# A change to a kernel

A Trainium2 kernel in Tile for eight cores. Each change is traced through the code before it is run; then its result is given, and at the end why.

## The inputs

From the reference program:

~~~python
D_MODEL = 2048
BATCH = 1
SEQ = 256
DEPTH = 1
CTX_LEN = 256
GRID_W = 64
MLA_HEADS = 8
QK_NOPE_DIM = 128
QK_ROPE_DIM = 64
V_HEAD_DIM = 128
Q_LORA_RANK = 512
KV_LORA_RANK = 256
MLA_WIDTH = MLA_HEADS * V_HEAD_DIM
ATTN_SCALE = (QK_NOPE_DIM + QK_ROPE_DIM) ** -0.5
ROPE_BASE = 10000.0
Q_BLOCK = 128
CONV_WIDTH = D_MODEL - MLA_WIDTH
CONV_K = 3
Q_END = Q_LORA_RANK
KV_END = Q_END + KV_LORA_RANK
KR_END = KV_END + QK_ROPE_DIM
IN_COLS = KR_END + 3 * CONV_WIDTH
N_EXPERTS = 32
N_EXPERT_GROUPS = 4
TOPK_GROUPS = 2
TOP_K = 4
EXPERT_FF = 256
SHARED_FF = 512
ROUTED_SCALE = 2.5
N_MOD = 6
NORM_EPS = 1e-6
kernel_name = "hybrid_mla_shortconv_moe_dit_block"
_drawn_inputs = setup_float32
def setup_float32(seed: int = 0) -> dict:
    key = jax.random.key(0)
    ks = jax.random.split(key, 26)
    f32 = jnp.float32
    def nrm(k, shape, s):
        return jax.random.normal(k, shape, f32) * s
    def gain(k, shape):
        return 1.0 + 0.02 * jax.random.normal(k, shape, f32)
    d = D_MODEL
    return {
        "x": nrm(ks[0], (BATCH, SEQ, d), 1.0),
        "c": nrm(ks[1], (BATCH, d), 1.0),
        "ctx": nrm(ks[2], (BATCH, CTX_LEN, d), 1.0),
        "c_ctx": nrm(ks[3], (d,), 1.0),
        "w_mod": nrm(ks[4], (DEPTH, d, N_MOD * d), 0.5 * d ** -0.5),
        "b_mod": nrm(ks[5], (DEPTH, N_MOD * d), 0.02),
        "attn_norm": gain(ks[6], (DEPTH, d)),
        "w_in": nrm(ks[7], (DEPTH, d, IN_COLS), d ** -0.5),
        "q_a_norm": gain(ks[8], (DEPTH, Q_LORA_RANK)),
        "w_q_b": nrm(ks[9], (DEPTH, Q_LORA_RANK, MLA_HEADS * (QK_NOPE_DIM + QK_ROPE_DIM)), Q_LORA_RANK ** -0.5),
        "kv_a_norm": gain(ks[10], (DEPTH, KV_LORA_RANK)),
        "w_kv_b": nrm(ks[11], (DEPTH, KV_LORA_RANK, MLA_HEADS * (QK_NOPE_DIM + V_HEAD_DIM)), KV_LORA_RANK ** -0.5),
        "conv_w": nrm(ks[12], (DEPTH, CONV_K, CONV_WIDTH), CONV_K ** -0.5),
        "o_norm_mla": gain(ks[13], (DEPTH, MLA_WIDTH)),
        "o_norm_conv": gain(ks[14], (DEPTH, CONV_WIDTH)),
        "w_out": nrm(ks[15], (DEPTH, d, d), d ** -0.5),
        "ffn_norm": gain(ks[16], (DEPTH, d)),
        "w_router": nrm(ks[17], (DEPTH, d, N_EXPERTS), d ** -0.5),
        "router_bias": nrm(ks[18], (DEPTH, N_EXPERTS), 0.01),
        "w_exp_gate": nrm(ks[19], (DEPTH, N_EXPERTS, d, EXPERT_FF), d ** -0.5),
        "w_exp_up": nrm(ks[20], (DEPTH, N_EXPERTS, d, EXPERT_FF), d ** -0.5),
        "w_exp_down": nrm(ks[21], (DEPTH, N_EXPERTS, EXPERT_FF, d), EXPERT_FF ** -0.5),
        "w_sh_gate": nrm(ks[22], (DEPTH, d, SHARED_FF), d ** -0.5),
        "w_sh_up": nrm(ks[23], (DEPTH, d, SHARED_FF), d ** -0.5),
        "w_sh_down": nrm(ks[24], (DEPTH, SHARED_FF, d), SHARED_FF ** -0.5),
        "final_norm": gain(ks[25], (d,)),
    }
def setup_float32(seed=0):
    import zlib
    import numpy as np
    out = dict(_drawn_inputs(seed))
    spreads = {}
    factors = {'attn_norm': 3.251,
     'q_a_norm': 7.341,
     'o_norm_mla': 3.425,
     'o_norm_conv': 3.056,
     'final_norm': 2.717}
    for name, (base, spread) in spreads.items():
        noise = np.random.default_rng([zlib.crc32(name.encode()), seed]).standard_normal(out[name].shape)
        drawn = base * np.exp(spread * noise) if base else spread * noise
        out[name] = __import__('jax').numpy.asarray(drawn.astype(out[name].dtype))
    for name, factor in factors.items():
        out[name] = (out[name] * factor).astype(out[name].dtype)
    return out
def setup_inputs():
    return {k: jnp.asarray(v).astype(jnp.bfloat16) for k, v in setup_float32(0).items()}
~~~

## The kernel

This version passes the check below. Parts that the changes do not touch are left out, as marked.

~~~python
import numpy as np
import ml_dtypes
from concourse import mybir
import concourse.bass as bass
CORES = ("core_a", "core_b", "hbm")
BF = mybir.dt.bfloat16
HF = mybir.dt.float16
F32 = mybir.dt.float32
ALU = mybir.AluOpType
AF = mybir.ActivationFunctionType
AX = mybir.AxisListType
GROUPS = [list(range(8))]
EPS = 1e-6
ATTN_SCALE = 192.0 ** -0.5
def input_shard_spec():
    return {
        "x": (None, None, CORES),
        "ctx": (None, None, CORES),
        "attn_norm": (None, CORES),
        "ffn_norm": (None, CORES),
        "o_norm_mla": (None, CORES),
        "o_norm_conv": (None, CORES),
# ... lines 23 to 34 left out
CAP = 128
def _const_bf16():
    i = np.arange(128)
    ident = np.eye(128)
    fold = (i[:, None] % 64 == i[None, :] % 64).astype(np.float64)
    blk = (i[:, None] // 8 == i[None, :] // 8).astype(np.float64)
    sel = (i[:, None] == i[None, :] % 8).astype(np.float64)
    ones = np.ones((128, 128))
    tri = (i[:, None] < i[None, :]).astype(np.float64)
    iota = np.broadcast_to(np.arange(CAP), (128, CAP))
    return np.concatenate([ident, fold, blk, sel, ones, tri, iota], axis=1).astype(ml_dtypes.bfloat16)
def _rope_table():
    t = np.arange(256)
    inv = 10000.0 ** (-np.arange(16) / 16.0)
    row = (t // 64)[None, :] * inv[:, None]
    col = (t % 64)[None, :] * inv[:, None]
    ang = np.concatenate([row, row, col, col], axis=0)
    out = np.zeros((128, 512), np.float16)
    out[0:64, 0:256] = 1.0
    out[0:64, 256:512] = np.cos(ang)
    out[64:128, 256:512] = np.sin(ang)
    return out
def kernel(tc, ins, outs):
    nc = tc.nc
    V, S, G, T = nc.vector, nc.scalar, nc.gpsimd, nc.tensor
# ... lines 60 to 62 left out
    sync_dep = mybir.DependencyInfo(mybir.DependencyClass.Sync, mybir.DependencyReason.DATA)
    with (
        tc.sbuf_pool(name="sb", bufs=1) as sb,
        tc.sbuf_pool(name="wring", bufs=12) as wr_pool,
        tc.psum_pool(name="ps", bufs=8) as pp,
    ):
        def bank(name, dt=F32):
            return pp.tile([128, 512 if dt == F32 else 1024], dt, tag="bank", name=name)
        def wtile(name):
            return wr_pool.tile([128, 4096], BF, tag="W", name=name)
        def load(out, in_, after=None):
            i = nc.sync.dma_start(out=out, in_=in_)
            if after is not None:
                tc.add_manual_dep(i.ins, after.ins.name, sync_dep, reason="load order")
            return i
        sq8 = sb.tile([128, 8, 4], F32, name="sq8")
        mb = sb.tile([128, 5120], HF, name="mb")
        recvm = mb[:, 0:2560].rearrange("p (r f) -> p r f", r=8)
        fullm = mb[:, 2560:5120].rearrange("p (r f) -> p r f", r=8)
        nxa = sb.tile([128, 8, 512], HF, name="nxa")
        oca = sb.tile([128, 8, 130], F32, name="oca")
        oma = sb.tile([128, 8, 130], F32, name="oma")
        gf8 = sb.tile([8, 256], HF, name="gf8")
        rla = sb.tile([128, 8, 66], F32, name="rla")
        rlb = sb.tile([128, 8, 36], F32, name="rlb")
        hz = sb.tile([128, 512], HF, name="hz")
        htk = sb.tile([128, 8, 512], HF, name="htk")
        h2t = mb[:, 0:4096].rearrange("p (k f) -> p k f", k=16)
        zrf = nxa[:].rearrange("p r f -> p (r f)")
        zr = [zrf[:, t * 2048 : t * 2048 + 2048].rearrange("p (r f) -> p r f", r=8) for t in range(2)]
        finf = mb[:, 0:4096].bitcast(BF)
        fin = [finf[:, t * 2048 : t * 2048 + 2048].rearrange("p (r f) -> p r f", r=8) for t in range(2)]
        shared = [
# ... lines 96 to 98 left out
        slot = dict(zip((0, 1, 2, 3, 4, 5, 7, 8, 9, 10, 12, 13, 14, 15, 11), range(15)))
        cx = sb.tile([128, 4, 256], BF, name="cx")
        load(cx[:, 2:4, :], ins["x"][0].rearrange("(t p) d -> p t d", p=128))
        cb = sb.tile([128, 768 + CAP], BF, name="cb")
        S.dma_start(out=cx[:, 0:2, :], in_=ins["ctx"][0].rearrange("(t p) d -> p t d", p=128))
        cv = sb.tile([128, 2, 16], BF, name="cv")
        S.dma_start(out=cv[:, 0, :], in_=ins["c"][0].rearrange("(p k) -> p k", p=128))
        S.dma_start(out=cv[:, 1, :], in_=ins["c_ctx"][:].rearrange("(p k) -> p k", p=128))
        wm_view = ins["w_mod"][0].rearrange("(p k) (j c) -> j p k c", p=128, j=6)
        wmod = {}
        def load_mod(j, after=None):
            wmod[j] = wtile(f"wm{j}")
            load(
                wmod[j][:].rearrange("p (k c) -> p k c", k=16), wm_view[j][:, :, bass.ds(pid * 256, 256)], after
            )
        load_mod(1)
        S.dma_start(out=cb[:], in_=cb_d[:])
        vrow = sb.tile([14, 128], BF, name="vrow")
        vrow2 = sb.tile([13, 128], BF, name="vrow2")
# ... lines 118 to 131 left out
        sel8, ones, tri = cb[0:8, 384:512], cb[:, 512:640], cb[:, 640:768]
        iota = cb[:, 768 : 768 + CAP]
        mhalf = sb.tile([128, 8], F32, name="mhalf")
        V.memset(mhalf[:], -0.5)
        onesh = sb.tile([128, 128], HF, name="onesh")
        V.memset(onesh[:], 1.0)
        def rpow(ap, n):
            G.tensor_tensor(ap, ap, mhalf[:, 0:n], ALU.pow)
        def mean_eps(out, in_, n):
            V.tensor_scalar(out, in_, 1.0 / n, EPS, ALU.mult, ALU.add)
        with tc.collective(replica_groups=GROUPS, shared_outs=shared, sems=15) as cc, tc.manual_schedule():
            sems = list(cc.sems)
            def exchange(i, dst, src, **kw):
                inc = cc.remote_dma_broadcast_einops(dst, src, remote_sem=sems[slot[i]], **kw)
                return lambda: cc.wait_inc(sems[slot[i]], inc, acquire=[shared[slot[i]]])
            warmw = sb.tile([128, 512], HF, name="warmw")
            V.memset(warmw[:], 0.0)
            def warm(n, name):
                b = bank(name)
                for _ in range(n):
                    T.matmul(b[:], lhsT=warmw[:, 0:128], rhs=warmw[:], start=True, stop=True)
            warm(15, "warm_a")
            ssq = sb.tile([128, 4], F32, name="ssq")
            junk = sb.tile([128, 256], F32, name="junk")
            junk2 = sb.tile([128, 256], F32, name="junk2")
# ... lines 157 to 162 left out
            wi = sb.tile([128, 2, 832], BF, name="wi", tag="x_wi")
            load(wi[:], ins["w_in"][0][bass.ds(pid * 256, 256), 0:832].rearrange("(j p) c -> p j c", p=128))
            cs = sb.tile([128, 512], HF, name="cs", tag="x_cs")
            wkv = sb.tile([128, 2, 256], BF, name="wkv", tag="x_wkv")
            load(wkv[:], ins["w_kv_b"][0].rearrange("(n p) c -> p n c", p=128))
            wq = sb.tile([128, 4, 192], BF, name="wq", tag="x_wq")
# ... lines 169 to 176 left out
            def load_conv(g, after=None):
                load(wic[g], wc_view[:, :, bass.ds(pid * 128 + (832 + 1024 * g), 128)], after)
            load(cs[:], cs_d[:])
            fn8 = sb.tile([8, 256], BF, name="fn8")
            load(fn8[:], ins["final_norm"][:].rearrange("(q f) -> q f", q=8))
            rb1 = sb.tile([1, 32], BF, name="rb1")
            load(rb1[:], ins["router_bias"][:])
            load_conv(1)
            th = sb.tile([128, 2, 16], F32, name="th")
            S.activation(th[:], cv[:], AF.Exp, scale=-1.0)
            V.tensor_scalar(th[:], th[:], 1.0, None, ALU.add)
            V.reciprocal(th[:], th[:])
            sc = sb.tile([128, 16, 2], HF, name="sc")
            V.tensor_tensor(sc[:].rearrange("p k v -> p v k"), th[:], cv[:], ALU.mult)
            identh = sb.tile([128, 128], HF, name="identh")
            V.tensor_copy(identh[:], ident)
            pv = bank("pv", BF)
            vc = sb.tile([128, 48], F32, name="vc")
            def mod_mm(js, nv, name):
                pm = bank(name)
                for a, j in enumerate(js):
                    wj = wmod[j][:].rearrange("p (k c) -> p k c", k=16)
                    for t in range(2):
                        o = pm[:, (a * 2 + t) * nv : (a * 2 + t) * nv + nv]
                        for k in range(16):
                            T.matmul(
                                o, lhsT=wj[:, k, t * 128 : t * 128 + 128], rhs=sc[:, k, 0:nv],
                                start=(k == 0), stop=(k == 15),
                            )
                return pm
            def mod_out(pm, js, nv, name):
                res = sb.tile([128, len(js), 2, nv], F32, name=name + "s")
                for a, j in enumerate(js):
                    for v in range(nv):
                        V.tensor_tensor(
                            res[:, a, :, v],
                            pm[:, a * 2 * nv : (a + 1) * 2 * nv].rearrange("p (t v) -> p t v", v=nv)[:, :, v],
                            vc[:, 2 * j : 2 * j + 2], ALU.add,
                        )
                return res
            def bcast_cols(dst, col, n):
                for t in range(n):
                    V.tensor_scalar(dst[:, t, :], identh[:], col[:, t : t + 1], None, ALU.mult)
# ... lines 220 to 222 left out
            rx = sb.tile([128, 4], F32, name="rx")
# ... lines 224 to 226 left out
            dgx = sb.tile([128, 4, 128], HF, name="dgx", tag="x_dgx")
# ... lines 228 to 230 left out
            s1 = sb.tile([128, 2, 2], F32, name="s1")
# ... lines 232 to 243 left out
            nx = sb.tile([128, 2, 2, 256], HF, name="nx", tag="x_nx")
# ... lines 245 to 253 left out
            wkr = sb.tile([128, 2, 128], BF, name="wkr")
            def with_rot(dst, src):
                G.tensor_copy(dst[:, :, 0:64], src)
                d4 = dst[:, :, 64:128].rearrange("p n (b h f) -> p n b h f", b=2, h=2)
                s4 = src.rearrange("p n (b h f) -> p n b h f", b=2, h=2)
                for b in range(2):
                    G.tensor_scalar(d4[:, :, b, 0, :], s4[:, :, b, 1, :], -1.0, None, ALU.mult)
                    G.tensor_copy(d4[:, :, b, 1, :], s4[:, :, b, 0, :])
            with_rot(wkr[:], wi[:, :, 768:832])
            pm = sb.tile([128, 2560], HF, name="pm", tag="tD")
# ... lines 264 to 288 left out
            wqs = sb.tile([128, 4, 192], HF, name="wqs", tag="x_wqs")
            for n in range(4):
                V.tensor_scalar(wqs[:, n, :], wq[:, n, :], vc[:, 16 + n : 17 + n], None, ALU.mult)
            wqr = sb.tile([128, 4, 128], HF, name="wqr", tag="x_wqr")
            with_rot(wqr[:], wqs[:, :, 128:192])
            dgc = sb.tile([128, 3, 128], HF, name="dgc")
            bcast_cols(dgc, vc[:, 24:27], 3)
            wkvs = sb.tile([128, 2, 256], HF, name="wkvs", tag="x_wkvs")
# ... lines 297 to 303 left out
            redm = sb.tile([128, 320], HF, name="redm")
# ... lines 305 to 318 left out
            def conv_mm(g, ks=range(16)):
                if ks[0] == 0:
                    conv_bank[g] = bank(f"cv{g}")
                for k in ks:
                    T.matmul(
                        conv_bank[g][:, 0:256], lhsT=wic[g][:, k, :], rhs=nxa[:, k // 2, (k % 2) * 256 : (k % 2) * 256 + 256],
                        start=(k == 0), stop=(k == 15),
                    )
            conv_mm(1)
            gc = sb.tile([128, 256], F32, name="gc", tag="x_dgx")
            u = sb.tile([128, 258], HF, name="u", tag="x_u")
# ... lines 330 to 333 left out
            fsq = sb.tile([128, 2560], BF, name="fsq", tag="tD")
# ... lines 335 to 339 left out
            tk = sb.tile([128, 512], HF, name="tk", tag="x_tk")
# ... lines 341 to 351 left out
            rk = sb.tile([128, 6], F32, name="rk")
# ... lines 353 to 376 left out
            rkb = sb.tile([128, 512], F32, name="rkb", tag="x_rkb")
            S.copy(rkb[:], bk[:])
            kr = sb.tile([128, 512], HF, name="kr", tag="x_kr")
            S.copy(kr[:], bkr[:])
            qr = sb.tile([128, 256], HF, name="qr")
            V.tensor_tensor(qr[:], bq[:, 256:512], cs[:, 256:512], ALU.mult)
            qn = sb.tile([128, 256], HF, name="qn")
            S.copy(qn[:], bq[:, 0:256])
            dgk = sb.tile([128, 4, 128], HF, name="dgk", tag="x_dgk")
# ... lines 386 to 393 left out
            kn = sb.tile([128, 512], HF, name="kn", tag="x_kn")
            V.tensor_tensor(kn[:], brk[:], rkb[:], ALU.mult)
            rqs = sb.tile([128, 2], F32, name="rqs")
# ... lines 397 to 400 left out
            vv = sb.tile([128, 4, 128], HF, name="vv", tag="x_vv")
# ... lines 402 to 404 left out
            for h in range(2):
                m = sb.tile([128, 1], F32, name=f"mx{h}")
                V.tensor_reduce(m[:], bs[h][:], AX.X, ALU.max)
                V.tensor_scalar(m[:], m[:], rqs[:, h : h + 1], -1.0, ALU.mult, ALU.mult)
                p_ = sb.tile([128, 512], HF, name=f"pe{h}")
                s_ = sb.tile([128, 1], F32, name=f"sm{h}")
                S.activation(p_[:], bs[h][:], AF.Exp, bias=m[:], scale=rqs[:, h : h + 1], accum_out=s_[:])
                pe.append(p_)
                sm.append(s_)
            pts = sb.tile([128, 2, 4, 128], HF, name="pts", tag="x_pts")
            bo = bank("bo")
            pt, ds = [], []
            for h in range(2):
                V.reciprocal(sm[h][:], sm[h][:])
                d_ = sb.tile([128, 128], HF, name=f"dgs{h}")
                V.tensor_scalar(d_[:], identh[:], sm[h][:], None, ALU.mult)
                pt.append(bank(f"pt{h}"))
                for k in range(4):
                    T.matmul(
                        pt[h][:, k * 128 : k * 128 + 128], lhsT=pe[h][:, k * 128 : k * 128 + 128], rhs=d_[:],
                        start=True, stop=True,
                    )
                conv_mm(0, range(8 * h, 8 * h + 8))
            V.tensor_copy(pts[:, 0].rearrange("p k q -> p (k q)"), pt[0][:])
            S.copy(pts[:, 1].rearrange("p k q -> p (k q)"), pt[1][:])
            for h in range(2):
                for k in range(4):
# ... lines 432 to 439 left out
            gb = sb.tile([128, 256], F32, name="gb", tag="x_kr")
            S.copy(gb[:], conv_bank[0][:, 0:256])
            def send_heads(i, dst, src, gain, name, sc_):
                pay = sb.tile([128, 130], F32, name=name)
                sq = sb.tile([128, 256], BF, name=name + "q")
                S.activation(sq[:], src, AF.Square, scale=sc_)
                V.tensor_scalar(pay[:, 0:128].bitcast(HF), src, gain, sc_, ALU.mult, ALU.mult)
                b = bank(name + "b")
                for t in range(2):
                    T.matmul(b[:, t : t + 1], lhsT=sq[:, t * 128 : t * 128 + 128], rhs=ones[:, 0:1], start=True, stop=True)
                last = V.tensor_copy(pay[:, 128:130], b[:, 0:2])
                return exchange(i, dst, pay[:], repeat="R p f -> S p R f"), last
            wait5, pay5 = send_heads(5, oma[:], bo[:, 0:256], vc[:, 22:23], "om", 1.0)
            warm(5, "warm_f")
            y = sb.tile([128, 256], F32, name="y", tag="x_wqr")
            V.tensor_tensor(y[:], by[:, 0:256], gb[:], ALU.mult)
            wait4, pay4 = send_heads(4, oca[:], y[:], vc[:, 23:24], "oc", 1.0)
            load_mod(4, pay4)
            wrt = sb.tile([128, 2, 32], BF, name="wrt")
            load(wrt[:], ins["w_router"][0].rearrange("(n p) e -> p n e", p=128), pay4)
            load_mod(3, pay4)
            load(wsg[:, :, 0:64], ins["w_sh_gate"][0].rearrange("(n p) e -> p n e", p=128))
            m2 = mod_out(mod_mm([2], 1, "p2"), [2], 1, "m2")
            gac = sb.tile([128, 2, 128], HF, name="gac")
            for t in range(2):
                V.tensor_copy(gac[:, t, :], m2[:, 0, t, 0:1].to_broadcast([128, 128]))
            pga = bank("pga")
            for t in range(2):
                T.matmul(pga[:, t * 128 : t * 128 + 128], lhsT=gac[:, t, :], rhs=identh[:], start=True, stop=True)
            gab = sb.tile([128, 256], F32, name="gab", tag="x_wkv")
            S.copy(gab[:], pga[:, 0:256])
            def head_rstd(a, n, name):
                o = sb.tile([128, 2], F32, name=name)
                V.tensor_reduce(o[:], a[:, :, 128:130].rearrange("p r t -> p t r"), AX.X, ALU.add)
                mean_eps(o[:], o[:], n)
                rpow(o[:], 2)
                return o
            def out_mm(a, lo, name):
                b = bank(name)
                for t in range(2):
                    for r in range(8):
                        T.matmul(
                            b[:, t * 256 : t * 256 + 256],
                            lhsT=a[:, r, 0:128].bitcast(HF)[:, t * 128 : t * 128 + 128], rhs=wo3[:, lo + r, :],
                            start=(r == 0), stop=(r == 7),
                        )
                return b
            wait5()
            bA = out_mm(oma, 0, "bA")
# ... lines 489 to 492 left out
            hx = sb.tile([128, 2, 256], F32, name="hx", tag="x_wi")
            for t in range(2):
                V.scalar_tensor_tensor(
                    hx[:, t, :], bA[:, t * 256 : t * 256 + 256], rm[:, t : t + 1], gab[:], ALU.mult, ALU.mult
                )
                V.tensor_tensor(hx[:, t, :], hx[:, t, :], cx[:, 2 + t, :], ALU.add)
            bB = out_mm(oca, 8, "bB")
            p4 = mod_mm([4], 1, "p4")
            s2 = sb.tile([128, 2], F32, name="s2")
            hb = sb.tile([128, 2, 256], HF, name="hb", tag="x_kr")
            hy = sb.tile([128, 2, 256], F32, name="hy", tag="x_kn")
            hst = sb.tile([128, 2, 256], HF, name="hst", tag="x_dgk")
            pay8 = sb.tile([128, 66], F32, name="pay8")
            pht = bank("pht")
            warm(3, "warm_h")
            for t in range(2):
                V.scalar_tensor_tensor(
                    hy[:, t, :], bB[:, t * 256 : t * 256 + 256], rc[:, t : t + 1], gab[:], ALU.mult, ALU.mult
                )
                V.tensor_tensor(hb[:, t, :], hx[:, t, :], hy[:, t, :], ALU.add)
                S.activation(junk2[:], hb[:, t, :], AF.Square, accum_out=pay8[:, 64 + t : 65 + t])
                for j in range(2):
                    T.matmul(
                        pht[:, j * 256 + t * 128 : j * 256 + t * 128 + 128], lhsT=hb[:, t, j * 128 : j * 128 + 128],
                        rhs=identh[:], start=True, stop=True,
                    )
            m4 = mod_out(p4, [4], 1, "m4")
            V.scalar_tensor_tensor(s2[:], m4[:, 0, :, 0], 1.0, vc[:, 14:16], ALU.add, ALU.mult)
            V.tensor_scalar(hst[:, 0, :], pht[:, 0:256], s2[:, 0:1], None, ALU.mult)
            S.activation(hst[:, 1, :], pht[:, 256:512], AF.Copy, scale=s2[:, 1:2])
            plg = bank("plg")
            for t in range(2):
# ... lines 525 to 532 left out
            sfc = sb.tile([128, 2, 128], HF, name="sfc", tag="x_vv")
            V.tensor_copy(sfc[:], m3[:, 0, :, 0:1].to_broadcast([128, 2, 128]))
            payb = sb.tile([128, 36], F32, name="payb")
# ... lines 536 to 543 left out
            wait9 = exchange(9, hz[:], hb[:].rearrange("p t f -> p (t f)"), rearrange="R (S a) f -> S (a R) f")
            weg, weu, wed = {}, {}, {}
            def load_expert(e, kinds):
                for d, key, n in kinds:
                    a = wtile(f"{key}{e}")
                    d[e] = a[:].rearrange("p (n c) -> p n c", n=n)
                    load(d[e], ins[key][0, e].rearrange("(n p) c -> p n c", p=128))
            gu_w = ((weg, "w_exp_gate", 16), (weu, "w_exp_up", 16))
            dn_w = ((wed, "w_exp_down", 2),)
            load(wsg[:, :, 64:128], ins["w_sh_up"][0].rearrange("(n p) e -> p n e", p=128), pl8)
            load_mod(5, plb)
            load_expert(0, gu_w)
            warm(7, "warm_i")
            prb = bank("prb")
            T.matmul(prb[:, 0:32], lhsT=cb[0:1, 512:640], rhs=rb1[:], start=True, stop=True)
            rbh = sb.tile([128, 32], F32, name="rbh")
            V.tensor_scalar(rbh[:], prb[:, 0:32], 0.5, None, ALU.add)
            wait8()
            rl = sb.tile([128, 66], F32, name="rl")
            rt = sb.tile([128, 2], F32, name="rt")
            V.tensor_reduce(rl[:, 64:66], rla[:, :, 64:66].rearrange("p r c -> p c r"), AX.X, ALU.add)
            mean_eps(rt[:], rl[:, 64:66], 2048.0)
            rpow(rt[:], 2)
            V.tensor_reduce(rl[:, 0:64], rla[:, :, 0:64].rearrange("p r c -> p c r"), AX.X, ALU.add)
            wait11()
            prc = sb.tile([128, 32], F32, name="prc")
            V.tensor_reduce(prc[:], rlb[:, :, 0:32].rearrange("p r c -> p c r"), AX.X, ALU.add)
            sg = sb.tile([128, 2, 32], F32, name="sg")
            for t in range(2):
                V.scalar_tensor_tensor(
                    sg[:, t, :], rl[:, t * 32 : t * 32 + 32], rt[:, t : t + 1], prc[:], ALU.mult, ALU.add
                )
            S.activation(sg[:], sg[:], AF.Tanh, scale=0.5)
            dgr = sb.tile([128, 2, 128], HF, name="dgr")
            bcast_cols(dgr, rt, 2)
            gs = sb.tile([128, 2, 8], F32, name="gs")
            V.memset(gs[:], -1e30)
            se = sb.tile([128, 2, 32], F32, name="se")
            V.scalar_tensor_tensor(
                se[:], sg[:], 0.5, rbh[:].unsqueeze(1).to_broadcast([128, 2, 32]), ALU.mult, ALU.add
            )
            V.tensor_scalar(sg[:], sg[:], 0.5, 0.5, ALU.mult, ALU.add)
            m8 = sb.tile([128, 8, 8], F32, name="m8")
            for t in range(2):
                for g in range(4):
                    V.max(m8[:, t * 4 + g, :], se[:, t, g * 8 : g * 8 + 8])
            V.tensor_tensor(
                gs[:, :, 0:4], m8[:, :, 0].rearrange("p (t g) -> p t g", t=2),
                m8[:, :, 1].rearrange("p (t g) -> p t g", t=2), ALU.add,
            )
            g8 = sb.tile([128, 2, 8], F32, name="g8")
            k8 = sb.tile([128, 2, 8], F32, name="k8")
            gm = sb.tile([128, 2, 4], F32, name="gm")
            cm = sb.tile([128, 2, 32], F32, name="cm")
            wsum = sb.tile([128, 2], F32, name="wsum")
# ... lines 599 to 601 left out
            V.tensor_tensor(
                se[:].rearrange("p t (g e) -> p (t g) e", g=4), se[:].rearrange("p t (g e) -> p (t g) e", g=4),
                gm[:].rearrange("p t g -> p (t g)").unsqueeze(2).to_broadcast([128, 8, 8]), ALU.add,
            )
            for t in range(2):
# ... lines 607 to 611 left out
            own = sb.tile([128, 2, 4], F32, name="own")
            V.tensor_copy(own[:], cm[:, :, bass.ds(pid * 4, 4)])
            any_ = sb.tile([128, 2], F32, name="any")
            V.tensor_reduce(any_[:], own[:], AX.X, ALU.max)
            msk = sb.tile([128, 2], HF, name="msk")
            V.tensor_scalar(msk[:], any_[:], 0.0, None, ALU.is_gt)
            mskf = sb.tile([128, 2], F32, name="mskf")
            V.tensor_scalar(mskf[:], any_[:], 0.0, None, ALU.is_gt)
            s2f = sb.tile([128, 16], F32, name="s2f")
            sff = sb.tile([128, 16], F32, name="sff")
            S.copy(s2f[:].rearrange("p (r j) -> p r j", r=8), rlb[:, :, 34:36])
            S.copy(sff[:].rearrange("p (r j) -> p r j", r=8), rlb[:, :, 32:34])
            sfh = sb.tile([128, 16], HF, name="sfh")
            G.tensor_copy(sfh[:], sff[:])
# ... lines 626 to 628 left out
            for k in range(16):
                if k % 2 == 0:
                    b = bank(f"h2{k}")
                for t in range(2):
                    lo = t * 256 + (k % 2) * 128
                    T.matmul(
                        b[:, (k % 2) * 256 + t * 128 : (k % 2) * 256 + t * 128 + 128],
                        lhsT=htk[:, k // 2, lo : lo + 128], rhs=dgr[:, t, :], start=True, stop=True,
                    )
                if k % 2:
                    S.copy(h2t[:, k - 1 : k + 1, :].rearrange("p k f -> p (k f)"), b[:])
            pps = bank("pps")
            T.matmul(pps[:, 0:1], lhsT=tri, rhs=msk[:, 0:1], start=True, stop=True)
            T.matmul(pps[:, 1:2], lhsT=tri, rhs=msk[:, 1:2], start=True, stop=False)
            T.matmul(pps[:, 1:2], lhsT=ones, rhs=msk[:, 0:1], start=False, stop=True)
            T.matmul(pps[0:1, 2:3], lhsT=ones[:, 0:1], rhs=msk[:, 0:1], start=True, stop=False)
            T.matmul(pps[0:1, 2:3], lhsT=ones[:, 0:1], rhs=msk[:, 1:2], start=False, stop=True)
            cnt = sb.tile([1, 1], mybir.dt.int32, name="cnt")
            V.tensor_copy(cnt[:], pps[0:1, 2:3])
            mr = sb.tile([128, 2], F32, name="mr")
            V.tensor_tensor(mr[:], msk[:], rt[:], ALU.mult)
            pos = sb.tile([128, 2], F32, name="pos")
            V.tensor_copy(pos[:], pps[:, 0:2])
            pg = sb.tile([128, 2, CAP], HF, name="pg", tag="x_wq")
            pc = sb.tile([128, 2, CAP], HF, name="pc", tag="x_wqs")
            def one_hot(dst, w):
                for t in range(2):
                    V.tensor_scalar(dst[:, t, :], iota, pos[:, t : t + 1], w[:, t : t + 1], ALU.is_equal, ALU.mult)
            one_hot(pg, mr)
            hg = sb.tile([128, 16, CAP], HF, name="hg")
            def gather(dst, sel):
                for k in range(16):
                    b = bank(f"hg{k}")
                    for t in range(2):
                        lo = t * 256 + (k % 2) * 128
                        T.matmul(
                            b[:, 0:CAP], lhsT=htk[:, k // 2, lo : lo + 128], rhs=sel[:, t, :],
                            start=(t == 0), stop=(t == 1),
                        )
                    if k % 2:
                        S.activation(
                            dst[:, k, :], b[:, 0:CAP], AF.Identity, scale=s2f[:, k : k + 1], bias=sff[:, k : k + 1]
                        )
                    else:
                        V.tensor_scalar(
                            dst[:, k, :], b[:, 0:CAP], s2f[:, k : k + 1], sff[:, k : k + 1], ALU.mult, ALU.add
                        )
            gather(hg, pg)
            V.reciprocal(wsum[:], wsum[:])
            ocw = sb.tile([128, 2, 4], HF, name="ocw")
            for t in range(2):
                V.tensor_scalar(ocw[:, t, :], own[:, t, :], wsum[:, t : t + 1], 1.25, ALU.mult, ALU.mult)
            one_hot(pc, mskf)
            cw = sb.tile([128, 4], F32, name="cw")
            p2 = sb.tile([CAP, 256], HF, name="p2")
            atb = sb.tile([128, 2560], HF, name="atb", tag="tD")
            at = atb[:, 0 : 8 * CAP].rearrange("p (e f c) -> p e f c", e=4, f=2)
            at3 = atb[:, 1024:1536].rearrange("p (f c) -> p f c", f=2)
            sha = sb.tile([64, 256], HF, name="sha")
            ae = {}
            tgs = {}
            def half(e, src, w, name):
                b = bank(f"{name}{e}")
                for k in range(16):
                    T.matmul(b[:, 0:256], lhsT=src[:, k, :], rhs=w[e][:, k, :], start=(k == 0), stop=(k == 15))
                return b
            def gate(e, src):
                b = half(e, src, weg, "g")
                tg = sb.tile([CAP, 256], F32, tag="tg", bufs=2, name=f"tg{e}")
                S.activation(tg[:], b[:, 0:256], AF.Tanh, scale=0.5)
                V.scalar_tensor_tensor(tg[:], tg[:], 1.0, b[:, 0:256], ALU.add, ALU.mult)
                tgs[e] = tg
            def up(e, src, w):
                b = half(e, src, weu, "u")
                a = sb.tile([CAP, 256], HF, tag="ae", bufs=2, name=f"ae{e}")
                V.scalar_tensor_tensor(a[:], tgs[e][:], w[:, e : e + 1], b[:, 0:256], ALU.mult, ALU.mult)
                ae[e] = a
            def act_t(e, dst):
                b = bank(f"at{e}", HF)
                for f in range(2):
                    T.transpose(b[:, f * CAP : f * CAP + CAP], ae[e][:, f * 128 : f * 128 + 128], identh[:])
                S.copy(dst[:, e].rearrange("p f c -> p (f c)"), b[:, 0 : 2 * CAP])
            def down_c(e, b, c, src, last):
                for f in range(2):
                    T.matmul(
                        b[:], lhsT=src[:, e, f, :], rhs=wed[e][:, f, c * 512 : c * 512 + 512],
                        start=(e == 0 and f == 0), stop=(e == last and f == 1),
                    )
            def down(e, yb, src):
                for c in range(4):
                    if e == 0:
                        yb[c] = bank(f"ys{c}")
                    down_c(e, yb[c], c, src, 2)
            def slot_prep(sel, cw_, p2_):
                b = bank("cwb")
                for t in range(2):
                    T.matmul(b[:, 0:4], lhsT=sel[:, t, :], rhs=ocw[:, t, :], start=(t == 0), stop=(t == 1))
                V.tensor_copy(cw_, b[:, 0:4])
                b = bank("p2b", HF)
                for t in range(2):
                    T.transpose(b[:, t * 128 : t * 128 + 128], sel[:, t, :], identh[:])
                S.copy(p2_, b[:, 0:256])
            m5 = mod_out(mod_mm([5], 1, "p5"), [5], 1, "m5")
            gfb = sb.tile([128, 2], HF, name="gfb")
            V.tensor_copy(gfb[:], m5[:, 0, :, 0])
            pgf = bank("pgf")
            for t in range(2):
                T.matmul(pgf[0:1, t * 128 : t * 128 + 128], lhsT=gfb[:, t : t + 1], rhs=identh[:], start=True, stop=True)
            gf1 = sb.tile([1, 256], HF, name="gf1")
            lg = V.tensor_copy(gf1[:], pgf[0:1, 0:256])
            wait7 = exchange(7, gf8[:], gf1[:], repeat="R p f -> S (R p) f")
            load(wsd, ins["w_sh_down"][0], lg)
            load_expert(0, dn_w)
            load_expert(1, gu_w)
            load_expert(1, dn_w)
            load_expert(2, gu_w)
            load_expert(2, dn_w)
            load_expert(3, gu_w)
            load_expert(3, dn_w)
            crowd = nc.values_load(
                cnt[0:1, 0:1], engines=(mybir.EngineType.PE, mybir.EngineType.Activation, mybir.EngineType.DVE),
                skip_runtime_bounds_check_because="only compared with a constant, never an address",
            )
            gate(0, hg)
            slot_prep(pc, cw[:], p2[:])
            bsh = bank("bsh")
            for k in range(16):
# ... lines 756 to 759 left out
            shb = sb.tile([128, 1], F32, name="shb")
            V.tensor_copy(shb[:], bsb[:, 0:1])
            shg = sb.tile([128, 256], F32, name="shg", tag="x_rkb")
            S.activation(shg[:], bsh[:, 0:256], AF.Identity, bias=shb[:])
            shu = sb.tile([64, 256], F32, name="shu", tag="x_dgx")
            S.copy(shu[:], shg[64:128, :])
            shs = sb.tile([64, 256], F32, name="shs", tag="x_kn")
            S.activation(shs[:], shg[0:64, :], AF.Tanh, scale=0.5)
            V.scalar_tensor_tensor(shs[:], shs[:], 1.0, shg[0:64, :], ALU.add, ALU.mult)
            V.scalar_tensor_tensor(sha[:], shs[:], 0.5, shu[:], ALU.mult, ALU.mult)
            up(0, hg, cw)
            ysb = {}
            act_t(0, at)
            down(0, ysb, at)
            gate(1, hg)
            up(1, hg, cw)
            act_t(1, at)
            down(1, ysb, at)
            gate(2, hg)
            gfl = sb.tile([128, 512], F32, name="gfl", tag="x_pts")
            wait7()
            wait9()
            pgl = bank("pgl")
            T.matmul(pgl[:, 0:256], lhsT=sel8, rhs=gf8[:], start=True, stop=True)
            T.matmul(pgl[:, 256:512], lhsT=sel8, rhs=fn8[:], start=True, stop=True)
            V.tensor_copy(gfl[:], pgl[:])
            blkf = sb.tile([128, 128], F32, name="blkf")
            V.tensor_copy(blkf[:], blk)
            up(2, hg, cw)
            act_t(2, at)
            down(2, ysb, at)
            ys = sb.tile([CAP, 2048], HF, name="ys")
            for c in range(4):
                (V.tensor_copy if c % 2 else S.copy)(ys[:, c * 512 : c * 512 + 512], ysb[c][:])
            gate(3, hg)
            ys2 = htk[:, 0:4, :].rearrange("p r f -> p (r f)")
            p2b = htk[:, 4, 0:256]
            hg2 = mb[:, 0 : 16 * CAP].rearrange("p (k c) -> p k c", k=16)
            cw2 = sb.tile([128, 4], F32, name="cw2")
            with tc.If(crowd > CAP):
                V.tensor_scalar(pos[:], pos[:], -float(CAP), None, ALU.add)
                one_hot(pg, mr)
                one_hot(pc, mskf)
                gather(hg2, pg)
                slot_prep(pc, cw2[:], p2b)
                tg3 = tgs[3]
                for e in range(4):
                    tgr = sb.tile([CAP, 256], F32, tag="tgr", name=f"tgr{e}")
                    b = half(e, hg2, weg, "gr")
                    S.activation(tgr[:], b[:, 0:256], AF.Tanh, scale=0.5)
                    V.scalar_tensor_tensor(tgr[:], tgr[:], 1.0, b[:, 0:256], ALU.add, ALU.mult)
                    tgs[e] = tgr
                    up(e, hg2, cw2)
                    act_t(e, at)
                tgs[3] = tg3
                for c in range(4):
                    b = bank(f"yr{c}")
                    for e in range(4):
                        down_c(e, b, c, at, 3)
                    (V.tensor_copy if c % 2 else S.copy)(ys2[:, c * 512 : c * 512 + 512], b[:])
            yb = {}
            def scatter(t, cs_):
                for c in cs_:
                    yb[t, c] = bank(f"y{t}{c}")
                    T.matmul(
                        yb[t, c][:], lhsT=sha[:, t * 128 : t * 128 + 128], rhs=wsd[:, c * 512 : c * 512 + 512],
                        start=True, stop=False,
                    )
                for c in cs_:
                    T.matmul(
                        yb[t, c][:], lhsT=p2[:, t * 128 : t * 128 + 128], rhs=ys[:, c * 512 : c * 512 + 512],
                        start=False, stop=False,
                    )
            scatter(0, range(4))
            up(3, hg, cw)
            scatter(1, (0, 1))
            b3 = bank("b3")
            for f in range(2):
                T.matmul(
                    b3[:, f * 256 : f * 256 + 256], lhsT=ae[3][:, f * 128 : f * 128 + 128], rhs=p2[:],
                    start=True, stop=True,
                )
            S.copy(at3.rearrange("p f c -> p (f c)"), b3[:])
            scatter(1, (2, 3))
            with tc.If(crowd > CAP):
                for t in range(2):
                    for c in range(4):
                        T.matmul(
                            yb[t, c][:], lhsT=p2b[:, t * 128 : t * 128 + 128], rhs=ys2[:, c * 512 : c * 512 + 512],
                            start=False, stop=False,
                        )
            yy = sb.tile([128, 2, 8, 256], HF, name="yy")
            wait12 = []
            z = sb.tile([128, 2, 256], F32, name="z", tag="x_nx")
            fsum = sb.tile([128, 2], F32, name="fsum")
            rf = sb.tile([128, 2], F32, name="rf")
            fo = sb.tile([128, 2, 256], BF, name="fo", tag="x_tk")
            def combine(t):
                for c in range(4):
                    for f in range(2):
                        T.matmul(
                            yb[t, c][:], lhsT=at3[:, f, t * 128 : t * 128 + 128],
                            rhs=wed[3][:, f, c * 512 : c * 512 + 512], start=False, stop=(f == 1),
                        )
            def send(t):
                for c in range(4):
                    (V.tensor_copy if c % 2 else S.copy)(
                        yy[:, t, 2 * c : 2 * c + 2, :].rearrange("p q f -> p (q f)"), yb[t, c][:]
                    )
                wait12.append(exchange(12 + t, zr[t], yy[:, t], rearrange="R (S a) q f -> S (a q) R f"))
            wfin, lastf = [], []
            def finish(t):
                wait12[t]()
                bz = bank(f"bz{t}")
                for r in range(8):
                    T.matmul(bz[:, 0:256], lhsT=identh[:], rhs=zr[t][:, r, :], start=(r == 0), stop=(r == 7))
                V.tensor_tensor(z[:, t, :], bz[:, 0:256], gfl[:, 0:256], ALU.mult)
                V.tensor_tensor(z[:, t, :], z[:, t, :], hz[:, t * 256 : t * 256 + 256], ALU.add)
                S.activation(junk2[:], z[:, t, :], AF.Square, accum_out=fsum[:, t : t + 1])
                bn = bank(f"bn{t}")
                T.matmul(bn[:, 0:1], lhsT=blkf[:], rhs=fsum[:, t : t + 1], start=True, stop=True)
                mean_eps(rf[:, t : t + 1], bn[:, 0:1], 2048.0)
                rpow(rf[:, t : t + 1], 1)
                lastf.append(V.scalar_tensor_tensor(
                    fo[:, t, :], z[:, t, :], rf[:, t : t + 1], gfl[:, 256:512], ALU.mult, ALU.mult
                ))
                wfin.append(exchange(14 + t, fin[t], fo[:, t, :], repeat="R p f -> S p R f"))
            for t in range(2):
                combine(t)
                send(t)
            finish(0)
            finish(1)
            for t in range(2):
                wfin[t]()
                o = (nc.sync, S)[t].dma_start(
                    out=outs[0][0, t * 128 : t * 128 + 128, :].rearrange("(s a) (q f) -> (a q) s f", a=16, q=8),
                    in_=fin[t],
                )
                if t == 0:
                    tc.add_manual_dep(o.ins, lastf[1].ins.name, sync_dep, reason="after the last exchange starts")
~~~

## The check

Each version is built for the chip and then run in the instruction-level simulator with its race detector on. The run must end, and the outputs must be finite and agree with the reference within bounds. A version can fail by a data race, a semaphore race, a deadlock, NaN or inf, wrong values, a read of memory that it has not written, or a refusal by the build. The simulator fills memory that was never written with NaN and refuses most reads of bytes that still belong to an earlier tile. Tile gives a tile its slot at its first write; tiles of one tag take their slots in the order in which the code first writes them, while other ready work may be reordered; a deadlock over slots is found when the kernel is built.

## Change 1, to the kernel above

~~~diff
--- before.py
+++ after.py
@@ -66,7 +66,11 @@
         tc.sbuf_pool(name="wring", bufs=12) as wr_pool,
         tc.psum_pool(name="ps", bufs=8) as pp,
     ):
+        few = []
         def bank(name, dt=F32):
+            if few:
+                few.append(few.pop(0))
+                return few[-1] if dt == F32 else few[-1][:].bitcast(dt)
             return pp.tile([128, 512 if dt == F32 else 1024], dt, tag="bank", name=name)
         def wtile(name):
             return wr_pool.tile([128, 4096], BF, tag="W", name=name)
@@ -553,6 +557,7 @@
             load(wsg[:, :, 64:128], ins["w_sh_up"][0].rearrange("(n p) e -> p n e", p=128), pl8)
             load_mod(5, plb)
             load_expert(0, gu_w)
+            load_expert(0, dn_w)
             warm(7, "warm_i")
             prb = bank("prb")
             T.matmul(prb[:, 0:32], lhsT=cb[0:1, 512:640], rhs=rb1[:], start=True, stop=True)
@@ -683,7 +688,6 @@
             p2 = sb.tile([CAP, 256], HF, name="p2")
             atb = sb.tile([128, 2560], HF, name="atb", tag="tD")
             at = atb[:, 0 : 8 * CAP].rearrange("p (e f c) -> p e f c", e=4, f=2)
-            at3 = atb[:, 1024:1536].rearrange("p (f c) -> p f c", f=2)
             sha = sb.tile([64, 256], HF, name="sha")
             ae = {}
             tgs = {}
@@ -718,7 +722,7 @@
                 for c in range(4):
                     if e == 0:
                         yb[c] = bank(f"ys{c}")
-                    down_c(e, yb[c], c, src, 2)
+                    down_c(e, yb[c], c, src, 3)
             def slot_prep(sel, cw_, p2_):
                 b = bank("cwb")
                 for t in range(2):
@@ -738,13 +742,10 @@
             lg = V.tensor_copy(gf1[:], pgf[0:1, 0:256])
             wait7 = exchange(7, gf8[:], gf1[:], repeat="R p f -> S (R p) f")
             load(wsd, ins["w_sh_down"][0], lg)
-            load_expert(0, dn_w)
-            load_expert(1, gu_w)
-            load_expert(1, dn_w)
-            load_expert(2, gu_w)
-            load_expert(2, dn_w)
-            load_expert(3, gu_w)
-            load_expert(3, dn_w)
+            for e in range(1, 4):
+                load_expert(e, gu_w)
+            for e in range(1, 4):
+                load_expert(e, dn_w)
             crowd = nc.values_load(
                 cnt[0:1, 0:1], engines=(mybir.EngineType.PE, mybir.EngineType.Activation, mybir.EngineType.DVE),
                 skip_runtime_bounds_check_because="only compared with a constant, never an address",
@@ -774,7 +775,6 @@
             gate(1, hg)
             up(1, hg, cw)
             act_t(1, at)
-            down(1, ysb, at)
             gate(2, hg)
             gfl = sb.tile([128, 512], F32, name="gfl", tag="x_pts")
             wait7()
@@ -787,67 +787,52 @@
             V.tensor_copy(blkf[:], blk)
             up(2, hg, cw)
             act_t(2, at)
-            down(2, ysb, at)
-            ys = sb.tile([CAP, 2048], HF, name="ys")
-            for c in range(4):
-                (V.tensor_copy if c % 2 else S.copy)(ys[:, c * 512 : c * 512 + 512], ysb[c][:])
             gate(3, hg)
+            up(3, hg, cw)
+            act_t(3, at)
             ys2 = htk[:, 0:4, :].rearrange("p r f -> p (r f)")
             p2b = htk[:, 4, 0:256]
-            hg2 = mb[:, 0 : 16 * CAP].rearrange("p (k c) -> p k c", k=16)
-            cw2 = sb.tile([128, 4], F32, name="cw2")
+            at2 = atb[:, 8 * CAP : 16 * CAP].rearrange("p (e f c) -> p e f c", e=4, f=2)
             with tc.If(crowd > CAP):
+                few.extend([bank(f"few{i}") for i in range(4)])
                 V.tensor_scalar(pos[:], pos[:], -float(CAP), None, ALU.add)
                 one_hot(pg, mr)
                 one_hot(pc, mskf)
-                gather(hg2, pg)
-                slot_prep(pc, cw2[:], p2b)
-                tg3 = tgs[3]
+                gather(hg, pg)
+                slot_prep(pc, cw[:], p2b)
                 for e in range(4):
-                    tgr = sb.tile([CAP, 256], F32, tag="tgr", name=f"tgr{e}")
-                    b = half(e, hg2, weg, "gr")
-                    S.activation(tgr[:], b[:, 0:256], AF.Tanh, scale=0.5)
-                    V.scalar_tensor_tensor(tgr[:], tgr[:], 1.0, b[:, 0:256], ALU.add, ALU.mult)
-                    tgs[e] = tgr
-                    up(e, hg2, cw2)
-                    act_t(e, at)
-                tgs[3] = tg3
+                    gate(e, hg)
+                    up(e, hg, cw)
+                    act_t(e, at2)
                 for c in range(4):
                     b = bank(f"yr{c}")
                     for e in range(4):
-                        down_c(e, b, c, at, 3)
+                        down_c(e, b, c, at2, 3)
                     (V.tensor_copy if c % 2 else S.copy)(ys2[:, c * 512 : c * 512 + 512], b[:])
+                few.clear()
             yb = {}
-            def scatter(t, cs_):
-                for c in cs_:
+            def shared_part(t):
+                for c in range(4):
                     yb[t, c] = bank(f"y{t}{c}")
                     T.matmul(
                         yb[t, c][:], lhsT=sha[:, t * 128 : t * 128 + 128], rhs=wsd[:, c * 512 : c * 512 + 512],
                         start=True, stop=False,
                     )
-                for c in cs_:
-                    T.matmul(
-                        yb[t, c][:], lhsT=p2[:, t * 128 : t * 128 + 128], rhs=ys[:, c * 512 : c * 512 + 512],
-                        start=False, stop=False,
-                    )
-            scatter(0, range(4))
-            up(3, hg, cw)
-            scatter(1, (0, 1))
-            b3 = bank("b3")
-            for f in range(2):
-                T.matmul(
-                    b3[:, f * 256 : f * 256 + 256], lhsT=ae[3][:, f * 128 : f * 128 + 128], rhs=p2[:],
-                    start=True, stop=True,
-                )
-            S.copy(at3.rearrange("p f c -> p (f c)"), b3[:])
-            scatter(1, (2, 3))
-            with tc.If(crowd > CAP):
-                for t in range(2):
+            def scatter_rest(t):
+                with tc.If(crowd > CAP):
                     for c in range(4):
                         T.matmul(
                             yb[t, c][:], lhsT=p2b[:, t * 128 : t * 128 + 128], rhs=ys2[:, c * 512 : c * 512 + 512],
                             start=False, stop=False,
                         )
+            down(1, ysb, at)
+            shared_part(0)
+            scatter_rest(0)
+            down(2, ysb, at)
+            down(3, ysb, at)
+            ys = sb.tile([CAP, 2048], HF, name="ys")
+            for c in range(4):
+                (V.tensor_copy if c % 2 else S.copy)(ys[:, c * 512 : c * 512 + 512], ysb[c][:])
             yy = sb.tile([128, 2, 8, 256], HF, name="yy")
             wait12 = []
             z = sb.tile([128, 2, 256], F32, name="z", tag="x_nx")
@@ -856,11 +841,10 @@
             fo = sb.tile([128, 2, 256], BF, name="fo", tag="x_tk")
             def combine(t):
                 for c in range(4):
-                    for f in range(2):
-                        T.matmul(
-                            yb[t, c][:], lhsT=at3[:, f, t * 128 : t * 128 + 128],
-                            rhs=wed[3][:, f, c * 512 : c * 512 + 512], start=False, stop=(f == 1),
-                        )
+                    T.matmul(
+                        yb[t, c][:], lhsT=p2[:, t * 128 : t * 128 + 128], rhs=ys[:, c * 512 : c * 512 + 512],
+                        start=False, stop=True,
+                    )
             def send(t):
                 for c in range(4):
                     (V.tensor_copy if c % 2 else S.copy)(
@@ -884,9 +868,13 @@
                     fo[:, t, :], z[:, t, :], rf[:, t : t + 1], gfl[:, 256:512], ALU.mult, ALU.mult
                 ))
                 wfin.append(exchange(14 + t, fin[t], fo[:, t, :], repeat="R p f -> S p R f"))
-            for t in range(2):
-                combine(t)
-                send(t)
+            combine(0)
+            shared_part(1)
+            scatter_rest(1)
+            combine(1)
+            send(0)
+            send(1)
+            warm(5, "warm_z")
             finish(0)
             finish(1)
             for t in range(2):
~~~

### Trace

1. The diff, in order.
 - `bank`: when the new list `few` is non-empty, returns one of its tiles in rotation, bitcast for HF.
 - `load_expert(0, dn_w)` moves ahead of `warm_i`; tag W, 12 slots.
 - `at3` goes; `down` ends its groups at e=3.
 - Expert loads: gate/up of 1 to 3, then down of 1 to 3.
 - `down(1)`, `down(2)` move behind the first If; the `ys` copies follow `down(3)`.
 - `up(3)` moves ahead of the If, and `act_t(3, at)` is added there.
 - The If now uses `hg`, `cw`, tags tg and ae, the new `at2`, and four `few` banks.
 - `scatter` gives way to `shared_part`, and the old second If becomes `scatter_rest`, with an If per t.
 - `combine` becomes one matmul per c with `p2` and `ys`; the tail order changes; `warm(5, "warm_z")` is added.

2. Does `few` behave in Python? `few.extend([bank(f"few{i}") for i in range(4)])` builds the list while `few` is still empty, so four real pool tiles result. Call 1: `pop(0)` gives few0, it is appended, and `few[-1]` is few0. Call 2 gives few1, call 4 few3, call 5 few0 again. First writes therefore come in the order 0, 1, 2, 3. `few.clear()` runs at the end of the If body, so `shared_part` gets pool tiles again.

3. Are the bitcast views legal? `few[-1][:].bitcast(dt)` turns [128, 512] of 4 bytes into [128, 1024] of 2 bytes. `act_t` uses columns 0 to 255, and `p2b` the same. A transpose writes its input dtype; both inputs are HF. Runs of 128 two-byte elements start at bytes 0 and 256, so each pair fills an aligned word, as the Trainium skill's PSUM page requires. The next float use of that bank opens with `start=True`, which overwrites. That closes it.

4. PSUM slots, 8 banks. `down(0)` takes four (`ys0` to `ys3`) and holds them until the `ys` copies. Up to the If, g1, u1, at1, g2, pgl, u2, at2, g3, u3, at3 each have a reader printed before the If, and pass through the other four. In the If: 4 + few0..3 = 8. Every `few` tile has its last accessor within the If (the `yr` copies), so all four become free there. `shared_part(0)`: 4 ys + 4 yb[0] = 8. Then `down(2)`, `down(3)` take no new bank, and the copies free ys. `combine(0)` takes none; `shared_part(1)` takes those four. `warm_z` needs one: `send(0)` and `send(1)`, earlier in code, free them. Then bz0, bn0, bz1, bn1. At no point does a first write await a release that lies later in the code.

5. Do open accumulation groups survive? The ys groups open in `down(0)` (`e == 0 and f == 0`) and continue after the If. A `start=True` clears only its own bank, and the few and yb tiles are other live banks. `down(1)` and `down(2)` have start and stop False; `down(3)` with f=1 stops. For yb[t, c]: `shared_part` starts, the conditional matmul adds, `combine` ends. All of the chain's members run on TensorE, whose matmuls complete in program order. The sum is complete either way the condition goes.

6. W ring. New first-write order: wm5, eg0, eu0, ed0, then eg1, eu1, eg2, eu2, eg3, eu3, ed1, ed2, ed3. At ed0's new place, the visible tiles with readers still to come are wm5, eg0, eu0. wm2, wm3, wm4 have already had their `mod_mm`, as far as printed lines show (m3's lies among omitted lines, before `sfc`). At ed3 twelve expert tiles are live, exactly 12 slots, all read in or after the If. Must wm5 be gone? Its `mod_mm([5])` stands before these loads. The earlier version also kept twelve through its If with `wsd` read afterwards, so `wsd` needs no thirteenth slot. The declarations of `wsd` and `wo3` are left out, but neither changes.

7. Does anything the If overwrites still get read?
 - `hg`: read by `up(3)`, before the If; afterwards only inside, after `gather(hg, pg)` has rewritten all 16 columns.
 - `cw`: `up(0..3)` before; rewritten by `slot_prep(pc, cw[:], p2b)` after; not read behind the If.
 - `p2`: not touched inside, since the third argument is `p2b`. `combine` reads the first-round `p2`.
 - `at2`: elements 1024 to 2047 of `atb` (2560 long); `at` is 0 to 1023. So `down(1..3)` after the If read `at` untouched. Had the rerun used `at`, this would have failed.
 - `p2b`, `ys2`: rows 4 and 0 to 3 of `htk`, written after the gather's last read of `htk`; no printed reader of the original `htk` comes later.

8. Does `act_t(3, at)` have its source? `up(3, hg, cw)` just before writes `ae[3]`. It fills `at[:, 3]`, elements 768 to 1023, read by `down(3)`. Tag ae has two buffers: ae3 awaits ae1, read by `act_t(1)`. Inside, ae0 awaits ae2, read by `act_t(2)`. Tag tg likewise: inside, tg0 awaits tg2, whose reader is `up(2)`. `up(e)` reads `tgs[e]`, just set by `gate(e)`.

9. Engines under the conditions. `crowd` is loaded for PE, Activation and DVE. The first If uses V, S and T only; the two small ones only T. No Pool instruction or DMA falls inside. When the branch is skipped, `ys2` is not read either, the condition being the same.

10. Values. Round one: slots 0 to 127 with four experts summed in `ys`, scattered by `p2`. Expert 3 formerly came as ae3ᵀ·p2 times wed[3]; now as at[3] through ys, the same product regrouped. Round two uses `pos` − 128. Rounding to HF of a four-expert sum instead of three is small. Does the shared part count once? `shared_part(t)` is called once for each t.

11. Remote side. `zr` lies in `nxa`, `fin` in `mb`. `mb`'s last local readers were the `h2t` matmuls for `bsh` and, formerly, `hg2`; the latter is gone. A peer writes `fin[0]` only after its `wait12[0]`, which needs this core's `send(0)`; that reads yb[0], produced by PE after the `bsh` matmuls in program order. Exchanges 12, 13, 14, 15 keep their order, with `slot` and the waits unchanged.

12. `warm_z` reads `warmw`, set by its memset, with its own untagged slot. It writes a fresh bank that nobody reads, like the earlier warms. New SBUF tiles: none; `cw2` and the 1024-byte `tgr` tag disappear.

13. Weighing. The riskiest new access is the set of four `few` banks beside four open `ys` banks; `few.clear()` and the `yr` copies inside the If free them before `shared_part(0)`. The overwriting of `atb` is closed by `at2`'s range. What remains uncertain is the builder's handling of a bitcast PSUM view and the omitted ring users. The forecast is that it passes.

Verdict before the run: it passes the check (chance of passing: 83 in 100).

### Result

The version passed the check.

## Why change 1 passed

A near version deadlocked:

~~~text
concourse.bass_interp.DeadlockException: Deadlock detected!
Tile hg0_1370 (needed by I-1364, BassTileConditionalBlock from kernel.py::792) is waiting for a slot of tag 'bank' of pool 'ps' (bufs=8); only 4 of that tag's slots are held (by ys0_1214, ys1_1217, ys2_1220, ys3_1223), but this control-flow block can't start until as many are free as its body uses.
If the tiles on a line above must be live at the same time, raise bufs= for their tag or give some of them another tag.
Core 0, ins I-1654, InstMatmult from kernel.py::713 deadlocked waiting for instruction I-1364, BassTileConditionalBlock from kernel.py::792 to start in instruction I-1654
[cut]
~~~

From that version to this one:

~~~diff
--- before.py
+++ after.py
@@ -67,5 +67,9 @@
         tc.psum_pool(name="ps", bufs=8) as pp,
     ):
+        few = []
         def bank(name, dt=F32):
+            if few:
+                few.append(few.pop(0))
+                return few[-1] if dt == F32 else few[-1][:].bitcast(dt)
             return pp.tile([128, 512 if dt == F32 else 1024], dt, tag="bank", name=name)
         def wtile(name):
@@ -791,4 +795,5 @@
             at2 = atb[:, 8 * CAP : 16 * CAP].rearrange("p (e f c) -> p e f c", e=4, f=2)
             with tc.If(crowd > CAP):
+                few.extend([bank(f"few{i}") for i in range(4)])
                 V.tensor_scalar(pos[:], pos[:], -float(CAP), None, ALU.add)
                 one_hot(pg, mr)
@@ -805,4 +810,5 @@
                         down_c(e, b, c, at2, 3)
                     (V.tensor_copy if c % 2 else S.copy)(ys2[:, c * 512 : c * 512 + 512], b[:])
+                few.clear()
             yb = {}
             def shared_part(t):
~~~

The version could most easily have broken at the first `tc.If(crowd > CAP)`. The body is one discrete unit, and by the message it cannot start until as many slots of tag `bank` are free as its body uses.

At that point `ys0` to `ys3` are held: `down(0)` opened their groups, and the copies that free them stand behind `down(3)`, after the If. Four of the eight slots are left.

In the near version each `bank(...)` call of the body is its own tile: 16 in `gather`, 2 in `slot_prep`, 3 for each of 4 experts, 4 `yr` banks. The message shows `hg0_1370` refused a slot although "only 4 of that tag's slots are held". Reuse of a slot from tile to tile inside the body therefore did not lower the need to four. The `ys` slots are freed only by matmuls and copies coded after the If, and the matmul I-1654 waits for the block I-1364: a cycle.

`few.extend([bank(f"few{i}") for i in range(4)])` makes the body own exactly four tiles, and `return few[-1] if dt == F32 else few[-1][:].bitcast(dt)` serves every later call from them. Four held plus four needed is eight. `few.clear()` returns `shared_part` to pool tiles. That a block waits until as many slots are free as its body uses is stated by the message.

On a chip. No chip run of this version is shown, and a pass in the simulator leaves that open.

The trace in hindsight. The forecast was right. Step 4 decided it: four `ys` banks plus `few0` to `few3` make eight, and step 2's rotation confines every bank call of the body to those four. Step 4 treats the limit as simultaneous life; the message adds that a block needs all its slots free before it starts, which the same count satisfies.

Step 6's "The earlier version also kept twelve through its If" holds: that If read the gate, up and down tiles of all four experts, and `eu3` (in `up(3, hg, cw)`) and `ed3` (in `combine`) were read after it as well.

Steps 6 and 13 rested partly on left-out lines for `wsd` and the ring. The pass settles the build's acceptance of the bitcast views and the ring order.

To carry over. When PSUM groups that the body does not use stay open across a Tile If, count the distinct tiles of that tag which the body uses, up to `bufs`, not how many live at once: the slots those groups hold plus that count must fit `bufs`. The kernel at the top also allocates 34 such tiles in its first If and passed with eight slots, because its `ys` copies stand before that If and no `bank` slot is held there.
